# A change to a kernel

A Trainium2 kernel in Tile. Each change is traced through the code before it is run; then its result is given, and at the end why.

## The inputs

From the reference program:

~~~python
D_MODEL = 2048
BATCH = 1
SEQ = 256
DEPTH = 2
GRID_W = 64
CTX_LEN = 256
N_MIXERS = 3
EXPAND = 2
D_BRANCH = EXPAND * D_MODEL
FNET_GROUPS = 16
FNET_GROUP_DIM = D_BRANCH // FNET_GROUPS
ATTN_HEAD_DIM = 64
ATTN_Q_HEADS = D_BRANCH // ATTN_HEAD_DIM
ATTN_KV_HEADS = 8
ATTN_GROUP = ATTN_Q_HEADS // ATTN_KV_HEADS
WINDOW = 128
ATTN_BLOCK = 128
ROPE_BASE = 10000.0
GMLP_CHUNK = 128
GMLP_GROUPS = 16
GMLP_GROUP_DIM = D_BRANCH // GMLP_GROUPS
EPS = 1e-6
NEG_INF = -1e30
kernel_name = 'hybrid_fnet_swa_gmlp_prefix_dit'
_drawn_inputs = setup_inputs
def setup_inputs(seed: int = 0) -> dict:
    key = jax.random.key(seed)
    ks = jax.random.split(key, 18)
    n_of = [len(range(m, DEPTH, N_MIXERS)) for m in range(N_MIXERS)]
    kvw2 = 2 * ATTN_KV_HEADS * ATTN_HEAD_DIM
    def nrm(k, shape, s):
        return jax.random.normal(k, shape, jnp.float32) * s
    return {
        'x': nrm(ks[0], (BATCH, SEQ, D_MODEL), 1.0),
        'c': nrm(ks[1], (BATCH, D_MODEL), 1.0),
        'ctx': nrm(ks[2], (BATCH, CTX_LEN, D_MODEL), 1.0),
        'c_ctx': nrm(ks[3], (D_MODEL,), 1.0),
        'norm_g': 1.0 + nrm(ks[4], (DEPTH, D_MODEL), 0.02),
        'ada_w': nrm(ks[5], (DEPTH, D_MODEL, 3 * D_MODEL), 0.5 * D_MODEL ** -0.5),
        'ada_b': nrm(ks[6], (DEPTH, 3 * D_MODEL), 0.02),
        'w_out': nrm(ks[7], (DEPTH, D_BRANCH, D_MODEL), D_BRANCH ** -0.5),
        'fnet_w_in': nrm(ks[8], (n_of[0], D_MODEL, 2 * D_BRANCH), D_MODEL ** -0.5),
        'fnet_w_mix': nrm(ks[9], (n_of[0], FNET_GROUPS, FNET_GROUP_DIM, FNET_GROUP_DIM), FNET_GROUP_DIM ** -0.5),
        'attn_w_in': nrm(ks[10], (n_of[1], D_MODEL, 2 * D_BRANCH + kvw2), D_MODEL ** -0.5),
        'attn_sink': nrm(ks[11], (n_of[1], ATTN_Q_HEADS), 0.5),
        'gmlp_w_in': nrm(ks[12], (n_of[2], D_MODEL, 3 * D_BRANCH), D_MODEL ** -0.5),
        'gmlp_w_s': nrm(ks[13], (n_of[2], GMLP_GROUPS, GMLP_CHUNK, GMLP_CHUNK), GMLP_CHUNK ** -0.5),
        'gmlp_b_s': 1.0 + nrm(ks[14], (n_of[2], GMLP_GROUPS, GMLP_CHUNK), 0.02),
        'gmlp_ln_g': 1.0 + nrm(ks[15], (n_of[2], D_BRANCH), 0.02),
        'gmlp_ln_b': nrm(ks[16], (n_of[2], D_BRANCH), 0.02),
        'final_g': 1.0 + nrm(ks[17], (D_MODEL,), 0.02),
    }
def setup_inputs(seed=0):
    import zlib
    import numpy as np
    out = dict(_drawn_inputs(seed))
    spreads = {}
    factors = {'ctx': 4.084, 'norm_g': 8.0, 'ada_b': 4.499, 'attn_sink': 8.0, 'final_g': 2.823}
    for name, (base, spread) in spreads.items():
        noise = np.random.default_rng([zlib.crc32(name.encode()), seed]).standard_normal(out[name].shape)
        drawn = base * np.exp(spread * noise) if base else spread * noise
        out[name] = __import__('jax').numpy.asarray(drawn.astype(out[name].dtype))
    for name, factor in factors.items():
        out[name] = (out[name] * factor).astype(out[name].dtype)
    return out
~~~

## The kernel

This version passes the check below. Parts that the changes do not touch are left out, as marked.

~~~python
from contextlib import ExitStack, contextmanager, nullcontext
import numpy as np
import concourse.bass as bass
import concourse.tile as tile
from concourse import mybir
from concourse._compat import with_exitstack
from concourse.masks import make_identity
F32 = mybir.dt.float32
F32R = mybir.dt.float32r
F16 = mybir.dt.float16
BF16 = mybir.dt.bfloat16
AF = mybir.ActivationFunctionType
ALU = mybir.AluOpType
AX = mybir.AxisListType
P = 128
D = 2048
KT = D // P
DB = 4096
NB = DB // P
N = 256
G = 16
GD = 256
EPS = 1e-6
PS = 32768.0
@with_exitstack
def tile_dit(ctx: ExitStack, tc: tile.TileContext, a: dict, out: bass.AP):
    nc = tc.nc
    V, S, PE, GP = nc.vector, nc.scalar, nc.tensor, nc.gpsimd
    const = ctx.enter_context(tc.tile_pool(name="const", bufs=1))
    rawp = ctx.enter_context(tc.tile_pool(name="raw", bufs=3))
    wsp = ctx.enter_context(tc.tile_pool(name="ws", bufs=6))
    actp = ctx.enter_context(tc.tile_pool(name="act", bufs=33))
    pp = ctx.enter_context(tc.tile_pool(name="ps", bufs=8, space=bass.MemoryType.PSUM))
    dram = ctx.enter_context(tc.tile_pool(name="dram", bufs=1, space=bass.MemoryType.DRAM))
    def psum():
        return pp.tile([P, 512], F32, tag="ps", name="ps")
    def raw(src, q=None):
        t = rawp.tile([P, D], F32, tag="raw", name="raw")
        n = src.shape[-1]
        last_dma[0] = (q or nc.sync).dma_start(t[:, :n], src).ins
        return t
    last_dma = [None]
    def act(dt=F32):
        return actp.tile([P, 512], dt, tag="act", name="act")
    def cload(name, shape, q=None, pool=const):
        t = pool.tile(shape, F32, tag=name, name=name)
        (q or nc.gpsimd).dma_start(t, a[name])
        return t
    last_cast, last_sub = [None], [None]
    def split(h, l, src):
        last_cast[0] = S.copy(h, src).ins
        last_sub[0] = V.tensor_tensor(l, src, h.bitcast(F32), op=ALU.subtract).ins
    def half_split(t, i):
        h = wsp.tile([P, 1024], F32R, tag="ws", name="wh")
        l = wsp.tile([P, 1024], F32R, tag="ws", name="wl")
        split(h, l, t[:, i * 1024 : (i + 1) * 1024])
        return h, l
    def ws_split(t):
        return [half_split(t, i) for i in range(2)]
    def mm3(o, wh, wl, xh, xl, start, stop):
        PE.matmul(o, wh, xh, start=start, stop=False)
        PE.matmul(o, wh, xl, start=False, stop=False)
        return PE.matmul(o, wl, xh, start=False, stop=stop).ins
    def rsqrt(pool, src, w, tag, ahead=None, high=None):
        v = pool.tile([P, w], F32, tag=tag + "v", name=tag + "v")
        t = pool.tile([P, w], F32, tag=tag + "s", name=tag + "s")
        r = pool.tile([P, w], F32, tag=tag + "r", name=tag + "r")
        if ahead is None:
            V.tensor_scalar(v, src, 1.0 / D, EPS, op0=ALU.mult, op1=ALU.add)
        else:
            V.tensor_scalar(v, ahead, 1.0 / D, EPS, op0=ALU.mult, op1=ALU.add)
            V.scalar_tensor_tensor(v, src, 1.0 / D, v, op0=ALU.mult, op1=ALU.add).ins
        pow_end[0] = GP.tensor_tensor(r, v, mhalf[:, 0:w], op=ALU.pow).ins
        V.tensor_tensor(t, r, r, op=ALU.mult)
        V.scalar_tensor_tensor(t, t, -0.5, v, op0=ALU.mult, op1=ALU.mult)
        if high is not None:
            V.scalar_tensor_tensor(high, t, 1.5, r, op0=ALU.add, op1=ALU.mult)
        V.scalar_tensor_tensor(r, t, 1.5, r, op0=ALU.add, op1=ALU.mult)
        return r
    ident = const.tile([P, P], F32, name="ident")
    make_identity(nc, ident)
    ones = const.tile([P, 1], F32, name="ones")
    GP.memset(ones, 1.0)
    mhalf, pow_end = const.tile([P, 4], F32, name="mhalf"), [None]
    GP.memset(mhalf, -0.5)
    def bcast_rows(r4, dst):
        o = psum()
        for t in range(4):
            PE.matmul(o[:, t * P : (t + 1) * P], r4[:, t : t + 1].broadcast_to([P, P]), ident, start=True, stop=True)
        S.copy(dst, o)
    gs0 = const.tile([P, KT, 2], F32, name="gs0")
    sh0 = const.tile([P, KT, 2], F32, name="sh0")
    gt0 = const.tile([P, KT, 2], F32, name="gt0")
    gs1 = const.tile([P, KT, 2], F32, name="gs1")
    sh1 = const.tile([P, KT, 2], F32, name="sh1")
    gt1 = const.tile([P, KT, 1], F32, name="gt1")
# ... lines 97 to 101 left out
    def load_uh(g, kh, ld=raw, *until):
        return ld(a["wu"][g, kh], *until)[:, : 8 * 2 * 127].rearrange("p (k s c) -> p k s c", k=8, s=2)
    def fold_uh(v, g, kh):
        m = wsp.tile([P, 8, 127], F32, tag="ws", name="wm")
        fold_end[0] = V.tensor_tensor(m, v[:, :, 0, :], v[:, :, 1, :], op=ALU.subtract).ins
        if g < 2:
            t = wsp.tile([P, 8, 127], F32, tag="ws", name="wp")
# ... lines 109 to 116 left out
    def split_part(nm, t):
        l = wfp.tile([P, 8, 127], F32R, tag="wf", name=f"w{nm}l")
        h = wfp.tile([P, 8, 127], F32R, tag="wf", name=f"w{nm}h")
        split(h, l, t)
        return h, l
    def split_uh(v, m):
        return {"m": split_part("m", m), "p": split_part("p", v)}
    lay0 = ctx.enter_context(ExitStack())
    adap = lay0.enter_context(tc.tile_pool(name="ada", bufs=1))
    r_bc = adap.tile([P, 512], F32, name="r_bc")
    c32 = adap.tile([P, KT, 32], F32, name="c32")
    GP.memset(c32, 0.0)
    V.tensor_copy(c32[:, :, 0:2], cc)
    hx = []
    us = ctx.enter_context(ExitStack())
    sta = ctx.enter_context(ExitStack())
    std = ctx.enter_context(ExitStack())
    sx = sta.enter_context(tc.tile_pool(name="sx", reuse_waits="tile", bufs=1))
    with tc.tile_pool(name="st", reuse_waits="tile", bufs=1, side="right") as st:
        xn = [sx.tile([P, D], F32, name=f"xn{t}") for t in range(4)]
        for t in range(4):
            nc.sync.dma_start(xn[t], a["x2"][t * P : (t + 1) * P, :])
        ss = st.tile([P, 4], F32, name="ss")
        rr = st.tile([P, 4], F32, name="rr")
        f0 = st.tile([P, KT, 2], F32, name="f0")
        sh16 = st.tile([P, KT, 2], F32, name="sh16")
        dump = st.tile([P, D], F32, tag="raw2", name="dump", bufs=2)
        sxd = std.enter_context(tc.tile_pool(name="sxd", reuse_waits="tile", bufs=1, side="right"))
        dm = sxd.tile([P, 2, N], F32, name="dm")
        nc.scalar.dma_start(dm, a["dmat"])
        dh = sxd.tile([P, 4, N], F32R, name="dh")
        dl = sxd.tile([P, 4, N], F32R, name="dl")
        for t in range(4):
# ... lines 150 to 152 left out
            V.tensor_scalar(dh[:, t], dm[:, t % 2], rr[:, t : t + 1], None, op0=ALU.mult)
            V.scalar_tensor_tensor(dl[:, t], dm[:, t % 2], rr[:, t : t + 1], dh[:, t].bitcast(F32), op0=ALU.mult, op1=ALU.subtract)
        ring = [["raw", -1] for _ in range(3)] + [["raw2", -1], ["raw2", 0]] + [["raw3", -1] for _ in range(2)]
        def raw_st(src, until, slots=7, kind=None):
            slot = min([r for r in ring[:slots] if kind in (None, r[0])], key=lambda r: r[1])
            slot[1] = until
            if slot[0] == "raw":
                return raw(src)
            t = (st if slot[0] == "raw2" else sxd).tile([P, D], F32, tag=slot[0], name=slot[0], bufs=2)
            nc.sync.dma_start(t[:, : src.shape[-1]], src)
            return t
        pe_end = [None]
        @contextmanager
        def pe_next():
            with tc.issue_after(pe_end[0]) if pe_end[0] else nullcontext():
                yield
# ... lines 169 to 171 left out
        def ada_tile(i):
            nb, which, kg = i // 8, 1 - i // 4 % 2, i % 4
            t = raw_st(a["awp"][which, nb, kg], i / 2)
            if kg == 0:
                oa[0] = psum()
            for j in range(4):
                with pe_next():
                    r = PE.matmul(oa[0][j * 32 : (j + 1) * 32, :], c32[:, kg * 4 + j, :], t[:, j * 512 : (j + 1) * 512], start=kg == 0, stop=kg == 3)
            pe_end[0] = r.ins
        def ada_rows():
            rows = st.tile([P, 512], F32, tag="rows", name="rows")
            rows_end[0] = S.copy(rows, oa[0]).ins
            return rows
        def ada_fin(nb, which, rows):
            o2 = psum()
            with pe_next():
                for j in range(4):
                    r = PE.transpose(o2[:, j * P : (j + 1) * P], rows[:, j * P : (j + 1) * P], ident)
            pe_end[0] = r.ins
            kq = slice(nb * 4, nb * 4 + 4)
            dst = (sh0, gs0)[which][:, kq, :]
            V.tensor_reduce(dst, o2.rearrange("p (a j s) -> p a s j", a=4, j=4)[:, :, 0:2, :], axis=AX.X, op=ALU.add)
            V.tensor_tensor(dst, dst, adab[:, 0, which, kq], op=ALU.add)
            if which:
                V.scalar_tensor_tensor(dst, dst, 1.0, ng[:, 0, kq], op0=ALU.add, op1=ALU.mult)
        def fix_f0(nb):
            kq = slice(nb * 4, nb * 4 + 4)
            V.tensor_scalar(sh16[:, kq], sh0[:, kq], 16.0, None, op0=ALU.mult)
            V.tensor_tensor(f0[:, kq], f0[:, kq], gs0[:, kq], op=ALU.mult)
            V.tensor_tensor(f0[:, kq], f0[:, kq], sh16[:, kq], op=ALU.add)
            for k in range(nb * 4, nb * 4 + 4):
                h, l = hx[k]
                V.tensor_copy(h[:, :, 0], f0[:, k, :])
                f0_end[0] = V.tensor_tensor(l[:, :, 0], f0[:, k, :], h[:, :, 0].bitcast(F32), op=ALU.subtract).ins
        xs, od = {}, {}
        def x_split(nb, ss_=(0, 1)):
            for s in ss_:
                hl = [wsp.tile([P, 1024], F32R, tag="ws", name=n_) for n_ in ("xh", "xl")]
                for t in range(2):
                    h, l = (w[:, t * 512 : (t + 1) * 512] for w in hl)
                    x = xn[s * 2 + t][:, nb * 512 : (nb + 1) * 512]
                    if nb:
                        split(h, l, x)
                    else:
                        V.tensor_copy(h, x)
                        V.tensor_tensor(l, x, h.bitcast(F32), op=ALU.subtract)
                    xs[nb, s * 2 + t] = (h, l)
        def dft_unit(k, ss_=(0, 1)):
            nb, j = k // 4, k % 4
            if k not in od:
                od[k] = psum()
            q = slice(j * P, (j + 1) * P)
            for s, tt in [(s, tt) for s in ss_ for tt in range(2)]:
                t = s * 2 + tt
                h, l = xs[nb, t]
                with pe_next():
                    r = mm3(od[k][:, s * N : (s + 1) * N], h[:, q], l[:, q], dh[:, t, :], dl[:, t, :], tt == 0, tt == 1)
            pe_end[0] = r
        def evac_dft(k):
            o = od.pop(k)
            r = act()
            S.copy(r, o)
            V.tensor_copy(f0[:, k, :], o[:, 0::N])
            hx.append(r)
        scale_end, scale_act = [None], [None]
        def scale_hx(k):
            r = hx[k]
            h, l = act(F32R), act(F32R)
            for s in range(2):
                q = slice(s * N, (s + 1) * N)
                scale_act[0] = S.activation(h[:, q], r[:, q], AF.Copy, scale=gs0[:, k, s : s + 1]).ins
                scale_end[0] = V.scalar_tensor_tensor(l[:, q], r[:, q], gs0[:, k, s : s + 1], h[:, q].bitcast(F32), op0=ALU.mult, op1=ALU.subtract).ins
            hx[k] = (h.rearrange("p (s j) -> p s j", s=2), l.rearrange("p (s j) -> p s j", s=2))
# ... lines 245 to 261 left out
        def sp_step(k):
            if k == 0:
                ou[0]["s"] = psum()[0:32, 0:260].rearrange("p (s j) -> p s j", s=2)
            h, l = hx[k]
            q = slice(k * 32, (k + 1) * 32)
            return mm3(ou[0]["s"], sph[:, q], spl[:, q], h[:, :, 0:130], l[:, :, 0:130], k == 0, k == KT - 1)
# ... lines 268 to 274 left out
        def fill_pe(n):
            for _ in range(n):
                g, nm, k = fill.pop(0)
                with pe_next():
                    r = sp_step(k) if nm == "s" else u_step(g, nm, k)
            pe_end[0] = r
# ... lines 281 to 332 left out
        wfp = us.enter_context(tc.tile_pool(name="wfp", reuse_waits="tile", bufs=8))
# ... lines 334 to 344 left out
        ua = us.enter_context(tc.tile_pool(name="ua", reuse_waits="tile", bufs=2))
        m_end = [None] * 3
        def load_m(g):
            m = ua.tile([P, 2, GD], F32, tag="m", name="m", bufs=1)
            nc.scalar.dma_start(m, a["wm"][g])
            mt = wsp.tile([P, 2, GD], F32, tag="ws", name="mt")
            lr = ua.tile([P, 2, GD], F32R, tag="ml", name="ml")
            mh = ua.tile([P, 2, GD], F32R, tag="mh", name="mh")
# ... lines 353 to 364 left out
            pqh = ua.tile([P, 512], F32R, tag="pqh", name="pqh")
            pql = ua.tile([P, 512], F32R, tag="pql", name="pql")
            split(pqh, pql, o)
            sp = ua.tile([96, GD], F32R, tag="sp", name="sp")
# ... lines 369 to 371 left out
        cst = ua.tile([P, 4, P], F32, name="cst", bufs=1)
        nc.scalar.dma_start(cst, a["cst"])
        ch = ua.tile([P, 4, P], F32R, name="ch", bufs=1)
        cl = ua.tile([P, 4, P], F32R, name="cl", bufs=1)
        mk = cload("mk", [96, G], nc.scalar, adap)
        wsr = wsp.tile([P, 512], F32, tag="ws", name="wsr")
# ... lines 378 to 390 left out
        spw = wsp.tile([P, 1024], F32R, tag="ws", name="spw")
# ... lines 392 to 424 left out
        def split_ws(nm, t):
            l = wsp.tile([P, 8, 127], F32R, tag="ws", name=f"w{nm}l")
            h = wsp.tile([P, 8, 127], F32R, tag="ws", name=f"w{nm}h")
            split(h, l, t)
            return h, l
        def fold_2(kh, nm):
            v = v2[kh]
            if nm == "p":
                V.tensor_tensor(v[:, :, 0, :], v[:, :, 0, :], v[:, :, 1, :], op=ALU.add)
                return
            m = wsp.tile([P, 8, 127], F32, tag="ws", name="wm")
            fold_end[0] = V.tensor_tensor(m, v[:, :, 0, :], v[:, :, 1, :], op=ALU.subtract).ins
            return m
# ... lines 438 to 478 left out
    fd = [dram.tile([P, 512], F32, name=f"fd{b}") for b in range(NB)]
    up = us.enter_context(tc.tile_pool(name="up", reuse_waits="tile", bufs=2))
# ... lines 481 to 483 left out
    def after_evac(g):
        with tc.issue_after(evacs[g][0]), tc.issue_after(evacs[g][1]):
            yield
    asp = up.tile([96, 2, 130], F32R, name="asp", bufs=1)
    for g in range(G):
# ... lines 489 to 512 left out
        if g == 0:
            am = []
            for i in range(2):
                mh = up.tile([P, 2, P], F32R, name=f"mh{i}", bufs=1)
                ml = up.tile([P, 2, P], F32R, name=f"ml{i}", bufs=1)
# ... lines 518 to 532 left out
        def part(xs, ks=range(KT)):
            for nm, c0, c1 in xs:
                if nm not in oa:
                    oa[nm] = psum()[0:127, 0 : 2 * (c1 - c0)].rearrange("p (s j) -> p s j", s=2)
            for k in ks:
                for nm, c0, c1 in xs:
                    wh, wl = w[k // 8][nm]
                    h, l = hx[k]
                    r = mm3(oa[nm], wh[:, k % 8, :], wl[:, k % 8, :], h[:, :, c0:c1], l[:, :, c0:c1], k == 0, k == KT - 1)
            return r
# ... lines 543 to 563 left out
        ph = up.tile([127, 2, 130], F32R, tag="aph", name="aph")
        pl = up.tile([127, 2, 130], F32R, tag="apl", name="apl")
        split(ph, pl, oa["p"])
        evacs.append((last_cast[0], last_sub[0]))
        def mix(g=g, mh=mh, ml=ml, ph=ph, pl=pl, pqh=pqh, pql=pql, sp=sp):
            for db in range(2):
# ... lines 570 to 575 left out
                gcv = gc[:, 0:260].rearrange("p (s j) -> p s j", s=2)
                PE.matmul(gcv, sp[:, q], asp, start=True, stop=False)
                mm3(gcv, pqh[0:127, q], pql[0:127, q], ph, pl, False, True)
                gsb = up.tile([P, 2, P], F32, tag="gsb", name="gsb")
                S.copy(gsb, gv)
                ft = up.tile([P, 2, N], F32, tag="ft", name="ft")
                V.tensor_tensor(ft[:, :, 0:128], gcv[:, :, 0:128], gsb, op=ALU.subtract)
                ft_end[0] = V.tensor_tensor(ft[:, :, 129:256], gcv[:, :, 1:128], gsb[:, :, 1:128], op=ALU.add).ins
                if g == G - 3:
                    ft_end[1] = ft_end[0]
                ft_end[2] = S.copy(ft[:, :, 128:129], gcv[:, :, 128:129]).ins
                (nc.gpsimd if 0 < g < G - 2 else nc.scalar).dma_start(fd[g * 2 + db], ft.rearrange("p s j -> p (s j)"))
        if g == G - 1:
            mix()
    us.close()
    def ada_done(i):
        layer, which, dst = ((0, 2, gt0), (1, 1, gs1), (1, 0, sh1), (1, 2, gt1))[i]
        ns = dst.shape[-1]
        V.tensor_tensor(acc[:, i, 0:2, :, 0:ns], acc[:, i, 0:2, :, 0:ns], acc[:, i, 2:4, :, 0:ns], op=ALU.add)
        V.tensor_tensor(dst, acc[:, i, 0, :, 0:ns], acc[:, i, 1, :, 0:ns], op=ALU.add)
        V.tensor_tensor(dst, dst, adab[:, layer, which, :, 0:ns], op=ALU.add)
        if (layer, which) == (1, 1):
            V.scalar_tensor_tensor(dst, dst, 1.0, ng[:, 1], op0=ALU.add, op1=ALU.mult)
    def ada_jobs():
        for pieces in ((0,), (1, 2, 3)):
            for kh in range(2):
                cb = adap.tile([P, 2, 1024], F32, tag="cb", name="cb")
                with tc.issue_after(hs_end[2]):
                    nc.gpsimd.dma_start(cb, a["crow"][:, kh].broadcast_to([P, 2, 1024]))
                with tc.issue_after(hs_end[1]):
                    S.activation(cb, cb, AF.Silu)
# ... lines 607 to 620 left out
    adat = lay0.enter_context(tc.tile_pool(name="adat", bufs=1))
    junk = adat.tile([P, 512], F32, name="junk")
    acc = adat.tile([P, 4, 4, KT, 2], F32, name="acc")
    with tc.tile_pool(name="yp", reuse_waits="tile", bufs=32) as ypool:
        ys = []
        for b in range(NB):
            y = ypool.tile([P, 512], F32, tag="y", name="y")
# ... lines 628 to 630 left out
        def make_hs(k):
            xt = act()
            hs_end[2] = nc.gpsimd.dma_start(xt, a["xT"][:, k, :]).ins
            h, l = act(F32R), act(F32R)
            for s in range(2):
                q = slice(s * N, (s + 1) * N)
                t = xt[:, q]
                with tc.issue_after(ft_end[1]):
                    V.scalar_tensor_tensor(t, t, gs0[:, k, s : s + 1], r_bc[:, q], op0=ALU.mult, op1=ALU.mult)
                hs_end[1] = S.activation(h[:, q], t, AF.Identity, bias=sh0[:, k, s : s + 1]).ins
                hs_end[0] = V.scalar_tensor_tensor(l[:, q], t, sh0[:, k, s : s + 1], h[:, q].bitcast(F32), op0=ALU.add, op1=ALU.subtract).ins
            hs.append((h, l))
        with tc.tile_pool(name="zp", reuse_waits="tile", bufs=2) as zp:
            def z_out(b, o):
                y = ys[b]
                z = zp.tile([P, 512], F32, tag="z", name="z")
                S.activation(z, o, AF.Silu)
                V.tensor_tensor(y, y, z, op=ALU.mult)
                if b >= 4:
                    with tc.issue_after(hs_end[0]) if b < 8 else nullcontext():
                        for _ in range(2 if b in (10, 17, 24) else 1):
                            next(ada)
# ... lines 653 to 684 left out
        def y_split0(i):
            for j in range(2):
                h, l = act(F32R), act(F32R)
                split(h, l, ys[i % 16 * 2 + j])
                yy[i, j] = (h, l)
        def evac0(k, o):
            t = xin.pop(0)
            t2 = act()
            for s in range(2):
                q = slice(s * N, (s + 1) * N)
# ... lines 695 to 704 left out
        def row_sums(i):
            for t in range(4):
                st_end[0] = PE.matmul(sums[i // 2][:, (i % 2 * 4 + t) * 64 : (i % 2 * 4 + t + 1) * 64], sqs[i][:, t * P : (t + 1) * P], ones.broadcast_to([P, 64]), start=True, stop=True).ins
        xin, sq_end, st_end, sums = [], [None], [None], []
        identr = act(F32R)[:, 0:P]
        S.copy(identr, ident)
        ada_rate = {2: 2, 4: 2, 6: 2, 14: 0, 15: 0, 16: 0, 25: 2, 26: 2, 27: 2, 28: 2, 29: 0, 30: 0, 31: 0}
        y_split0(0)
        for i in range(32):
# ... lines 714 to 722 left out
            if kg >= 12:
                for k in range(sw * 8 + (kg - 12) * 2, sw * 8 + (kg - 12) * 2 + 2):
                    t = act()
                    nc.gpsimd.dma_start(t, a["xT"][:, k, :])
                    xin.append(t)
# ... lines 728 to 742 left out
    x1d = dram.tile([2, P, D], F32, name="x1d")
    gated = dram.tile([1, D], F32, name="gated")
    def x1_turn(tb, c):
        o = psum()
        for j in range(4):
            PE.transpose(o[:, j * P : (j + 1) * P], x1[c * 4 + j][:, tb * P : (tb + 1) * P], ident)
        t = act()
        S.copy(t, o)
        nc.sync.dma_start(x1d[tb, :, c * 512 : (c + 1) * 512], t)
    sums.append(psum())
    for i in (2, 3):
        row_sums(i)
    ssum = [const.tile([P, 4], F32, name=f"ssum{i}") for i in range(2)]
    for d, b in zip(ssum, sums):
        V.tensor_reduce(d, b.rearrange("p (i t c) -> p t i c", i=2, t=4)[:, :, :, 0], axis=AX.X, op=ALU.add)
    r4h = const.tile([P, 4], F32R, name="r4h")
    r4l = const.tile([P, 4], F32R, name="r4l")
    r4 = rsqrt(const, ssum[1], 4, "q", ssum[0], r4h)
    V.tensor_tensor(r4l, r4, r4h.bitcast(F32), op=ALU.subtract)
    r_bc1 = act()
    with tc.issue_after(st_end[0]):
        o = psum()
        PE.transpose(o[0:KT, 0:P], gt1.rearrange("p k s -> p (k s)"), ident)
        gr = const.tile([KT, P], F32, name="gr")
        S.copy(gr, o[0:KT, 0:P])
        with tc.issue_after(pow_end[0]):
            nc.gpsimd.dma_start(gated.rearrange("o (k p) -> (o k) p", p=P), gr)
        for c, tb in ((0, 0), (0, 1), (1, 0), (1, 1), (2, 0)):
            x1_turn(tb, c)
    r_ps = [psum()[:, 0:N] for _ in range(2)]
    for t in range(4):
        for i, rp in enumerate((r4h, r4l)):
            bc_end = PE.matmul(r_ps[t // 2][:, t % 2 * P : (t % 2 + 1) * P], rp[:, t : t + 1].broadcast_to([P, P]), identr, start=i == 0 and t % 2 == 0, stop=i == 1 and t % 2 == 1).ins
    with tc.issue_after(bc_end):
        x1_turn(1, 2)
    lay0.close()
    l1c = ctx.enter_context(tc.tile_pool(name="l1c", reuse_waits="tile", bufs=1))
    rope = cload("rope", [P, 2, 2, 64], pool=l1c)
    mask = cload("mask", [P, 2, 512], pool=l1c)
    sink = cload("sink", [P, 64], pool=l1c)
    nsink = l1c.tile([P, 64], F32, name="nsink")
    V.tensor_scalar(nsink, sink, -1.0, None, op0=ALU.mult)
    V.tensor_scalar(sink, sink, -float(np.log(PS)), None, op0=ALU.add)
    def roped(dst, src, tb, pool, tag="rt", eng=V):
        t2 = pool.tile([P, 512], F32, tag=tag, name="rt")
        sv = src.rearrange("p (h d) -> p h d", d=64)
        eng.tensor_tensor(dst.rearrange("p (h d) -> p h d", d=64), sv, rope[:, 0, tb, :].unsqueeze(1).broadcast_to([P, 8, 64]), op=ALU.mult)
        s4 = src.rearrange("p (h a t i) -> p h a t i", a=2, t=2, i=16)
        t4 = t2.rearrange("p (h a t i) -> p h a t i", a=2, t=2, i=16)
        sn = rope[:, 1, tb, :].rearrange("p (a t i) -> p a t i", a=2, t=2)
        for t in range(2):
            eng.tensor_tensor(t4[:, :, :, t, :], s4[:, :, :, 1 - t, :], sn[:, :, t, :].unsqueeze(1).broadcast_to([P, 8, 2, 16]), op=ALU.mult)
        eng.tensor_tensor(dst, dst, t2, op=ALU.add)
    with tc.tile_pool(name="h1", reuse_waits="tile", bufs=16) as h1p:
        hx1 = []
        v01, vlo = [], []
        kT = []
        with tc.tile_pool(name="kvp", reuse_waits="tile", bufs=2) as kvp:
            hc1 = []
            for k in range(KT):
                hx = h1p.tile([P, 512], F32R, tag="h1", name="h1")
                hc = kvp.tile([P, 512], F32R, tag="h1c", name="h1c", bufs=16)
                t = kvp.tile([P, 512], F32, tag="ht", name="ht")
                for s, h in ((0, hx), (1, hc)):
                    q = slice(s * N, (s + 1) * N)
                    V.scalar_tensor_tensor(t[:, q], x1[k][:, q], gs1[:, k, s : s + 1], r_bc1[:, q] if k else r_ps[s], op0=ALU.mult, op1=ALU.mult)
                    a_ = S.activation(h[:, 0:N], t[:, q], AF.Identity, bias=sh1[:, k, s : s + 1]).ins
                    if s == 0:
                        a_end = a_
                    e = V.scalar_tensor_tensor(h[:, N : 2 * N], t[:, q], sh1[:, k, s : s + 1], h[:, 0:N].bitcast(F32), op0=ALU.add, op1=ALU.subtract).ins
                if k == 0:
                    h_end = [e] + [S.copy(r_bc1[:, i * N : (i + 1) * N], r_ps[i]) for i in range(2)]
                    with tc.issue_after(bc_end), tc.issue_after(a_end):
                        x1_turn(0, 3)
                        x1_turn(1, 3)
                hx1.append(hx)
                hc1.append(hc)
            o = [[psum() for _ in range(2)] for _ in range(4)]
            for kg in range(8):
                with tc.issue_after(h_end[0]), tc.issue_after(sq_end[0]):
                    w = ws_split(raw(a["wkv"][kg])) if kg else [w0, half_split(wr, 1)]
                for j in range(2):
                    k = kg * 2 + j
                    wh, wl = w[j]
                    for tb in range(4):
                        h = (hx1, hc1)[tb // 2][k]
                        c = (tb % 2) * P
                        for kv in range(2):
                            q = slice(kv * 512, (kv + 1) * 512)
                            mm3(o[tb][kv], h[:, c : c + P], h[:, N + c : N + c + P], wh[:, q], wl[:, q], k == 0, k == KT - 1)
            kr = []
            for tb in range(4):
                src = o[tb][1].rearrange("p (h d) -> p h d", d=64)
                va, vb = (actp.tile([P, 8, P], BF16, tag="act", name="v") for _ in range(2))
                rest = act()
                rv = rest.rearrange("p (h d) -> p h d", d=64)
                S.copy(va[:, :, 0:64], src)
                V.tensor_tensor(rv, src, va[:, :, 0:64], op=ALU.subtract)
                S.copy(va[:, :, 64:128], rv)
                GP.memset(vb[:, :, 64:128], 0.0)
                GP.tensor_tensor(vb[:, :, 0:64], rv, va[:, :, 64:128], op=ALU.subtract)
                v01.append(va)
                vlo.append(vb)
                t = kvp.tile([P, 512], F32, tag="kr", name="kr", bufs=4)
                if tb < 2:
                    roped(t, o[tb][0], tb, kvp)
                else:
                    S.copy(t, o[tb][0])
                kr.append(t)
            for hp in range(4):
                o = psum()
                for tb in range(4):
                    PE.transpose(o[:, tb * P : (tb + 1) * P], kr[tb][:, hp * P : (hp + 1) * P], ident)
                t = act()
                S.copy(t, o)
                kT.append(t)
        y1 = []
        raw1, fin = [None], []
        oA, curw, kg1, yh = [], [None], [0], []
        with tc.tile_pool(name="at", reuse_waits="tile", bufs=2) as at:
            kk, qq, obs, szs = {}, {}, {}, {}
            defer = []
            def w1_next():
                n = kg1[0]
                kg1[0] += 1
                if n % 2 == 0:
                    raw1[0] = raw(a["wo1a"][n // 2])
                return half_split(raw1[0], n % 2)
            def y_split(k):
                if 16 <= k < 24:
                    t = act(F32R)
                else:
                    t = (h1p if k < 16 else fin[0]).tile([P, 512], F32R, tag="h1" if k < 16 else "ys", name="ys", bufs=16)
                split(t[:, 0:N], t[:, N : 2 * N], y1[k // 2][:, (k % 2) * N : (k % 2 + 1) * N])
                yh.append(t)
            def o1_step(k, os_, wh, wl):
                while len(yh) <= min(k + 4, NB - 1) and (len(yh) < 24 or fin):
                    y_split(len(yh))
                for tb in range(2):
                    mm3(os_[tb], yh[k][:, tb * P : (tb + 1) * P], yh[k][:, N + tb * P : N + (tb + 1) * P], wh, wl, k == 0, k == NB - 1)
            slot = [0]
            def prep_kk(hk):
                kkh = at.tile([P, 512], F32R, tag="kkh", name="kkh")
                kkl = at.tile([P, 512], F32R, tag="kkl", name="kkl")
                b = (hk % 2) * 64
                src = kT[hk // 2][b : b + 64, :]
                for c in (0, 64):
                    S.copy(kkh[c : c + 64, :], src)
                for c in (0, 64):
                    GP.tensor_tensor(kkl[c : c + 64, :], src, kkh[b : b + 64, :].bitcast(F32), op=ALU.subtract)
                kk[hk] = (kkh, kkl)
            def finish_q(hk, oq):
                qr = []
                for tb in range(2):
                    t = act()
                    if hk == 0:
                        roped(t, oq[tb], tb, actp, "act")
                    else:
                        t0 = act()
                        S.copy(t0, oq[tb])
                        roped(t, t0, tb, actp, "act", GP)
                    qr.append(t)
                if hk:
                    prep_kk(hk)
                for p2 in range(2):
                    defer.append((slot[0], lambda p2=p2: q_turn(hk, p2, qr)))
            def q_turn(hk, p2, qr):
                o = psum()
                for pr in range(2):
                    for tb in range(2):
                        c = (p2 * 2 + pr) * P
                        PE.transpose(o[:, (pr * 2 + tb) * P : (pr * 2 + tb + 1) * P], qr[tb][:, c : c + P], ident)
                qa = at.tile([P, 512], F32R, tag="qa", name="qa", bufs=3)
                qb = at.tile([P, 512], F32R, tag="qb", name="qb", bufs=3)
                S.copy(qa[0:64, :], o[0:64, :])
                S.copy(qb[64:128, :], o[64:128, :])
                V.tensor_tensor(qa[64:128, :], o[0:64, :], qa[0:64, :].bitcast(F32), op=ALU.subtract)
                V.tensor_tensor(qb[0:64, :], o[64:128, :], qb[64:128, :].bitcast(F32), op=ALU.subtract)
                qq[hk, p2] = (qa, qb)
            def units():
                order = [("q", 0)]
                for hk in range(8):
                    if hk < 7:
                        order.append(("q", hk + 1))
                    order += [("z", b) for b in range(hk * 4, hk * 4 + 4)]
                for kind, n in order:
                    if kind == "q":
# ... lines 930 to 942 left out
            def prep(u):
                kind, n, i, _ = u
                if kind == "o":
                    if i == 1:
                        return None
                    return w1_next()
                src = (kind, n, i // 2)
                if src not in raws1:
                    raws1[src] = raw(a["wq"][n, i // 2] if kind == "q" else a["wz1"][n])
                return half_split(raws1[src], i % 2)
            ready = {}
            def emit_unit():
# ... lines 955 to 959 left out
                if pos[0] + 1 < len(ulist):
                    ready[pos[0] + 1] = prep(ulist[pos[0] + 1])
                w = ready.pop(pos[0])
                pos[0] += 1
                kind, n, i, o = u
# ... lines 965 to 985 left out
                else:
                    if i == 0:
                        o.append(psum())
                    for k in range(i * 8, i * 8 + 8):
                        q = slice((k % 8) * P, (k % 8 + 1) * P)
                        for part in (0, 1) if k < KT - 1 else (1, 0):
                            if part == 0:
                                PE.matmul(o[0], wh[:, q], hx1[k], start=k == 0, stop=k == KT - 1)
                            else:
                                PE.matmul(o[0][:, 0:N], wl[:, q], hx1[k][:, 0:N], start=False, stop=False)
                    if i == 1:
                        th = at.tile([P, N], F32, tag="th", name="th", bufs=3)
                        zs = at.tile([P, N], F32, tag="zs", name="zs", bufs=1)
                        S.copy(zs, o[0][:, N : 2 * N])
                        V.tensor_tensor(zs, o[0][:, 0:N], zs, op=ALU.add)
                        S.activation(th, zs, AF.Tanh, scale=0.5)
                        V.scalar_tensor_tensor(th, th, 1.0, zs, op0=ALU.add, op1=ALU.mult)
                        szs[n] = th
                        emit_y(n)
            ydone = set()
            def emit_y(blk):
                if blk not in szs or (blk, 1) not in obs or blk in ydone:
                    return
                ydone.add(blk)
                if blk % 2 == 0:
                    y1.append(act())
                V.scalar_tensor_tensor(y1[blk // 2][:, (blk % 2) * N : (blk % 2 + 1) * N], obs[blk, 1], 0.5 / PS, szs.pop(blk), op0=ALU.mult, op1=ALU.mult)
            def stage_s(i):
                hk, blk, hh = i // 8, i // 2, i % 2
                p2, pr = (blk % 4) // 2, blk % 2
                kkh, kkl = kk[hk]
                q2 = qq[hk, p2][hh]
                pt = [at.tile([P, 512], F32, tag="p", name="p", bufs=3) for _ in range(2)]
                mx = at.tile([P, 2], F32, tag="mx", name="mx")
                sm = at.tile([P, 2], F32, tag="sm", name="sm")
                es = at.tile([P, 2], F32, tag="es", name="es")
                so = []
                for tb in range(2):
                    o = psum()
                    st = q2[:, (pr * 2 + tb) * P : (pr * 2 + tb + 1) * P]
                    PE.matmul(o, st, kkh, start=True, stop=False)
                    PE.matmul(o, st, kkl, start=False, stop=True)
                    V.tensor_tensor_reduce(o, o, mask[:, tb, :], -0.125, nsink[:, i : i + 1], ALU.add, ALU.min, mx[:, tb : tb + 1])
                    so.append(o)
                for tb in range(2):
                    S.activation(pt[tb], so[tb], AF.Exp, bias=mx[:, tb : tb + 1], scale=-1.0, accum_out=sm[:, tb : tb + 1])
                S.activation(es, mx, AF.Exp, bias=sink[:, i : i + 1])
                V.scalar_tensor_tensor(sm, sm, 1.0 / PS, es, op0=ALU.mult, op1=ALU.add)
                V.reciprocal(sm, sm)
                ft = at.tile([P, 8, 2, P], F16, tag="ft", name="ft", bufs=3)
                for tb in range(2):
                    f = at.tile([P, 1024], F16, tag="f", name="f", bufs=3)
                    S.activation(f[:, 0:512], pt[tb], AF.Copy, scale=sm[:, tb : tb + 1])
                    V.scalar_tensor_tensor(f[:, 512:1024], pt[tb], sm[:, tb : tb + 1], f[:, 0:512], op0=ALU.mult, op1=ALU.subtract)
                    nc.sync.dma_start_transpose(ft[:, :, tb, :], f)
                return ft
            def stage_o(i, ft):
                hk, blk, hh = i // 8, i // 2, i % 2
                oo = psum()
                for kb in range(4):
                    fh, fl = (ft[:, j, :, :].rearrange("p t q -> p (t q)") for j in (kb, 4 + kb))
                    PE.matmul(oo[:, 0:N], v01[kb][:, hk, :], fh, start=kb == 0, stop=False)
                    PE.matmul(oo[:, 0:N], v01[kb][:, hk, :], fl, start=False, stop=False)
                    PE.matmul(oo[:, 0:N], vlo[kb][:, hk, :], fh, start=False, stop=kb == 3)
                if hh == 0:
                    obs[blk, 0] = at.tile([P, N], F32, tag="ob", name="ob", bufs=4)
                ob = obs[blk, 0]
                t = at.tile([64, N], F32, tag="ot", name="ot", bufs=1)
                S.copy(t, oo[64:128, 0:N])
                V.tensor_tensor(ob[hh * 64 : hh * 64 + 64, :], oo[0:64, 0:N], t, op=ALU.add)
                if hh == 1:
                    obs[blk, 1] = ob
                    emit_y(blk)
            first = 10
            for i in range(first):
                emit_unit()
                if i >= 8 and defer:
                    defer.pop(0)[1]()
            def filler():
                j = slot[0]
                slot[0] += 1
                emit_unit()
                if defer and defer[0][0] + 2 < j:
                    defer.pop(0)[1]()
            pts = {}
            for i in range(66):
                if i % 8 == 0:
                    while defer:
                        defer.pop(0)[1]()
                if i < 64:
                    pts[i] = stage_s(i)
                filler()
                if i >= 2:
                    stage_o(i - 2, pts.pop(i - 2))
                filler()
        with tc.tile_pool(name="fin", reuse_waits="tile", bufs=1) as fp:
            fin.append(fp)
            gbc = fp.tile([P, D], F32, name="gbc")
            nc.gpsimd.dma_start(gbc, gated.broadcast_to([P, D]))
            x2 = []
            for tb in range(2):
                x2.append([act() for _ in range(4)])
                for c in range(4):
                    nc.gpsimd.dma_start(x2[tb][c], x1d[tb, :, c * 512 : (c + 1) * 512])
            fg = fp.tile([P, D], F32, name="fg")
            nc.gpsimd.dma_start(fg, a["fg"].broadcast_to([P, D]))
            ss = fp.tile([P, 9], F32, name="ss")
            sum_end = [None]
            def evac(tb, cb, o, c0=0, c1=512, col=None, square=True):
                col = tb * 4 + cb if col is None else col
                q, qx = slice(cb * 512 + c0, cb * 512 + c1), slice(c0, c1)
                t, x = act()[:, 0 : c1 - c0], x2[tb][cb][:, qx]
                V.tensor_tensor(t, o[:, qx], gbc[:, q], op=ALU.mult)
                sum_end[0] = V.tensor_tensor(x, x, t, op=ALU.add).ins
                if square:
                    S.activation(t, x, AF.Square, accum_out=ss[:, col : col + 1])
                if cb < 3:
                    GP.tensor_tensor(x, x, fg[:, q], op=ALU.mult)
            for k in range(12, NB, 2):
                w = w1_next()
# ... lines 1106 to 1123 left out
            def step(k, tb, wh, wl, q=slice(0, 512), first=0, last=NB - 1):
                mm3(o[tb][:, q], yh[k][:, tb * P : (tb + 1) * P], yh[k][:, N + tb * P : N + (tb + 1) * P], wh[:, q], wl[:, q], k == first, k == last)
            def finish(tb):
                s2, v, t2, r = (fp.tile([P, 1], F32, tag=n_, name=n_, bufs=2) for n_ in ("s2", "fv", "ft", "fr"))
# ... lines 1128 to 1131 left out
                last = ss[:, tb * 4 + n : tb * 4 + n + 1]
                GP.tensor_tensor(v, last, s2, op=ALU.add)
                GP.tensor_tensor(r, v, mhalf[:, 0:1], op=ALU.pow)
                V.tensor_tensor(t2, r, r, op=ALU.mult)
                V.scalar_tensor_tensor(t2, t2, -0.5 * D**0.5, v, op0=ALU.mult, op1=ALU.mult)
                V.scalar_tensor_tensor(r, t2, 1.5 * D**0.5, r, op0=ALU.add, op1=ALU.mult)
                wide = rawp.tile([P, D], F32, tag="raw", name="wide")
                for c, c0, c1 in ((2, 0, 256), (0, 0, 512), (2, 256, 512), (3, 0, 512), (1, 0, 512)):
# ... lines 1140 to 1150 left out
                    else:
                        S.activation(t, t, AF.Copy, scale=r)
                    (nc.scalar if tb and c == 1 else nc.sync).dma_start(out[tb * P : (tb + 1) * P, q], t)
            held = []
            for kg in range(8):
# ... lines 1156 to 1158 left out
                else:
                    w = []
                    for i in range(2):
                        if kg * 2 + i < 13:
                            for j in range(2):
                                h, l = act(F32R), act(F32R)
                                split(h, l, t[:, (i * 2 + j) * 512 : (i * 2 + j + 1) * 512])
                                w.append((h, l))
# ... lines 1167 to 1177 left out
            for k, w in held[:-4]:
                step(k, 1, *w, last=NB - 5)
            evac(1, 3, o[1], square=False)
            for h in range(2):
                q = slice(h * 256, h * 256 + 256)
# ... lines 1183 to 1187 left out
def _perm():
    j = np.arange(N)
    return np.where(j <= 128, j, 384 - j)
# ... lines 1191 to 1221 left out
def _layout(i):
    ac = np.ascontiguousarray
    perm = _perm()
    m = _tables()
    x, ctx = i["x"][0], i["ctx"][0]
    xp = np.concatenate([x[perm], ctx[perm]], 0)
    m["x2"] = xp
    m["xT"] = ac(xp.T.reshape(KT, P, 512).transpose(1, 0, 2))
# ... lines 1230 to 1238 left out
    u = wf[:, :DB].reshape(2, 8, P, G, GD)
    ab = np.stack([u[..., 1:128], u[..., 255:128:-1]], -2)
    m["wu"] = ac(ab.transpose(3, 0, 2, 1, 4, 5).reshape(G, 2, P, 8 * 2 * 127))
    sp = np.concatenate([wf[:, :DB].reshape(KT, P, G, GD)[..., 0], wf[:, :DB].reshape(KT, P, G, GD)[..., 128]], -1)
    m["wsp"] = ac(sp.transpose(1, 0, 2).reshape(P, KT * 32))
    wm = i["fnet_w_mix"][0]
    wa = np.concatenate([wm[:, 1:128], wm[:, 0:1]], 1)
# ... lines 1246 to 1264 left out
_OUT = (N, D)
def kernel(**inputs):
    import concourse.bacc as bacc
    from concourse.bass_utils import run_bass_kernel_spmd
    inputs = {k: np.asarray(v) for k, v in inputs.items()}
    arrays = _layout(inputs)
    nc = bacc.Bacc("TRN2", target_bir_lowering=False, num_devices=1)
    aps = {k: nc.dram_tensor(f"in_{k}", v.shape, F32, kind="ExternalInput").ap() for k, v in arrays.items()}
    out = nc.dram_tensor("out_0", _OUT, F32, kind="ExternalOutput").ap()
    with tile.TileContext(nc, schedule_with_timeline_sim=True) as tc:
        tile_dit(tc, aps, out)
    r = run_bass_kernel_spmd(nc, [{f"in_{k}": v for k, v in arrays.items()}], core_ids=[0])
    return r.results[0]["out_0"][np.argsort(_perm())][None]
~~~

## The check

Each version is built for the chip and then run in the instruction-level simulator with its race detector on. The run must end, and the outputs must be finite and agree with the reference within bounds. A version can fail by a data race, a semaphore race, a deadlock, NaN or inf, wrong values, a read of memory that it has not written, or a refusal by the build. The simulator fills memory that was never written with NaN and refuses most reads of bytes that still belong to an earlier tile. Tile gives a tile its slot at its first write; tiles of one tag take their slots in the order in which the code first writes them, while other ready work may be reordered; a deadlock over slots is found when the kernel is built.

## Change 1, to the kernel above

~~~diff
--- before.py
+++ after.py
@@ -8,7 +8,6 @@
 F32 = mybir.dt.float32
 F32R = mybir.dt.float32r
 F16 = mybir.dt.float16
-BF16 = mybir.dt.bfloat16
 AF = mybir.ActivationFunctionType
 ALU = mybir.AluOpType
 AX = mybir.AxisListType
@@ -22,6 +21,7 @@
 GD = 256
 EPS = 1e-6
 PS = 32768.0
+I32 = mybir.dt.int32
 @with_exitstack
 def tile_dit(ctx: ExitStack, tc: tile.TileContext, a: dict, out: bass.AP):
     nc = tc.nc
@@ -29,7 +29,7 @@
     const = ctx.enter_context(tc.tile_pool(name="const", bufs=1))
     rawp = ctx.enter_context(tc.tile_pool(name="raw", bufs=3))
     wsp = ctx.enter_context(tc.tile_pool(name="ws", bufs=6))
-    actp = ctx.enter_context(tc.tile_pool(name="act", bufs=33))
+    actp = ctx.enter_context(tc.tile_pool(name="act", bufs=32))
     pp = ctx.enter_context(tc.tile_pool(name="ps", bufs=8, space=bass.MemoryType.PSUM))
     dram = ctx.enter_context(tc.tile_pool(name="dram", bufs=1, space=bass.MemoryType.DRAM))
     def psum():
@@ -777,6 +777,8 @@
         x1_turn(1, 2)
     lay0.close()
     l1c = ctx.enter_context(tc.tile_pool(name="l1c", reuse_waits="tile", bufs=1))
+    oner = l1c.tile([P, P], F32R, name="oner")
+    S.activation(oner, ident, AF.Identity, bias=1.0, scale=0.0)
     rope = cload("rope", [P, 2, 2, 64], pool=l1c)
     mask = cload("mask", [P, 2, 512], pool=l1c)
     sink = cload("sink", [P, 64], pool=l1c)
@@ -795,7 +797,8 @@
         eng.tensor_tensor(dst, dst, t2, op=ALU.add)
     with tc.tile_pool(name="h1", reuse_waits="tile", bufs=16) as h1p:
         hx1 = []
-        v01, vlo = [], []
+        v01, vs = [], []
+        dsc = h1p.tile([P, 8], F32, name="dsc", bufs=1)
         kT = []
         with tc.tile_pool(name="kvp", reuse_waits="tile", bufs=2) as kvp:
             hc1 = []
@@ -832,17 +835,10 @@
                             mm3(o[tb][kv], h[:, c : c + P], h[:, N + c : N + c + P], wh[:, q], wl[:, q], k == 0, k == KT - 1)
             kr = []
             for tb in range(4):
-                src = o[tb][1].rearrange("p (h d) -> p h d", d=64)
-                va, vb = (actp.tile([P, 8, P], BF16, tag="act", name="v") for _ in range(2))
-                rest = act()
-                rv = rest.rearrange("p (h d) -> p h d", d=64)
-                S.copy(va[:, :, 0:64], src)
-                V.tensor_tensor(rv, src, va[:, :, 0:64], op=ALU.subtract)
-                S.copy(va[:, :, 64:128], rv)
-                GP.memset(vb[:, :, 64:128], 0.0)
-                GP.tensor_tensor(vb[:, :, 0:64], rv, va[:, :, 64:128], op=ALU.subtract)
-                v01.append(va)
-                vlo.append(vb)
+                t, ab = act(), act(F32R)
+                S.copy(t, o[tb][1])
+                S.activation(ab, o[tb][1], AF.Abs)
+                vs.append((t, ab))
                 t = kvp.tile([P, 512], F32, tag="kr", name="kr", bufs=4)
                 if tb < 2:
                     roped(t, o[tb][0], tb, kvp)
@@ -856,6 +852,30 @@
                 t = act()
                 S.copy(t, o)
                 kT.append(t)
+            l1 = psum()
+            for tb in range(4):
+                PE.matmul(l1, oner, vs[tb][1], start=tb == 0, stop=tb == 3)
+            l1s, up_, ex = act(), act(), act(I32)
+            V.tensor_scalar(l1s, l1, 2.0**-96, None, op0=ALU.max)
+            V.tensor_scalar(ex, l1s.bitcast(I32), 23, None, op0=ALU.logical_shift_right)
+            V.tensor_scalar(up_.bitcast(I32), ex, -1.0, 268.0, op0=ALU.mult, op1=ALU.add)
+            V.tensor_scalar(up_.bitcast(I32), up_.bitcast(I32), 23, None, op0=ALU.logical_shift_left)
+            V.tensor_scalar(ex, ex, -30.0, None, op0=ALU.add)
+            dn = wsp.tile([P, 8, 2, 64], F32, tag="ws", name="dn")
+            V.tensor_scalar(dn.bitcast(I32), ex.rearrange("p (h d) -> p h d", d=64).unsqueeze(2).broadcast_to([P, 8, 2, 64]), 23, None, op0=ALU.logical_shift_left)
+            for half in range(2):
+                o = psum()
+                for j in range(4):
+                    PE.transpose(o[:, j * P : (j + 1) * P], dn[:, half * 4 + j].rearrange("p c d -> p (c d)"), ident)
+                V.tensor_copy(dsc[:, half * 4 : half * 4 + 4], o[:, 0::P])
+            for tb in range(4):
+                t = vs[tb][0]
+                va = actp.tile([P, 8, P], F16, tag="act", name="v")
+                tv = t.rearrange("p (h d) -> p h d", d=64)
+                V.tensor_tensor(t, t, up_, op=ALU.mult)
+                S.copy(va[:, :, 0:64], tv)
+                GP.tensor_tensor(va[:, :, 64:128], tv, va[:, :, 0:64], op=ALU.subtract)
+                v01.append(va)
         y1 = []
         raw1, fin = [None], []
         oA, curw, kg1, yh = [], [None], [0], []
@@ -1009,7 +1029,7 @@
                 ydone.add(blk)
                 if blk % 2 == 0:
                     y1.append(act())
-                V.scalar_tensor_tensor(y1[blk // 2][:, (blk % 2) * N : (blk % 2 + 1) * N], obs[blk, 1], 0.5 / PS, szs.pop(blk), op0=ALU.mult, op1=ALU.mult)
+                V.scalar_tensor_tensor(y1[blk // 2][:, (blk % 2) * N : (blk % 2 + 1) * N], obs[blk, 1], dsc[:, blk // 4 : blk // 4 + 1], szs.pop(blk), op0=ALU.mult, op1=ALU.mult)
             def stage_s(i):
                 hk, blk, hh = i // 8, i // 2, i % 2
                 p2, pr = (blk % 4) // 2, blk % 2
@@ -1045,8 +1065,7 @@
                 for kb in range(4):
                     fh, fl = (ft[:, j, :, :].rearrange("p t q -> p (t q)") for j in (kb, 4 + kb))
                     PE.matmul(oo[:, 0:N], v01[kb][:, hk, :], fh, start=kb == 0, stop=False)
-                    PE.matmul(oo[:, 0:N], v01[kb][:, hk, :], fl, start=False, stop=False)
-                    PE.matmul(oo[:, 0:N], vlo[kb][:, hk, :], fh, start=False, stop=kb == 3)
+                    PE.matmul(oo[:, 0:N], v01[kb][:, hk, :], fl, start=False, stop=kb == 3)
                 if hh == 0:
                     obs[blk, 0] = at.tile([P, N], F32, tag="ob", name="ob", bufs=4)
                 ob = obs[blk, 0]
~~~

### Trace

1. The hunks, in diff order.
 - The `BF16` constant goes and `I32` comes.
 - `actp` falls from `bufs=33` to `bufs=32`. Every `act()` tile and every `tag="act"` tile, 2 KiB per partition each, shares this tag.
 - `oner` [128,128] F32R is added in `l1c` and written by a ScalarE activation.
 - `dsc` [128,8] F32 is added in `h1p`, and `vlo` becomes `vs`.
 - The V evacuation stores an F32 copy and an Abs in F32R, two act tiles per `tb`.
 - A new block after `kT` uses one psum tile for `l1`, the act tiles `l1s`, `up_` and `ex`, a `ws` tile `dn`, two psum tiles for transposes, and four F16 act tiles `va`.
 - `emit_y` scales by a column of `dsc`.
 - `stage_o` drops the `vlo` matmul and moves `stop` to the second one.

2. Names. `BF16` was used in the printed code only in the V block, which is replaced. The printed uses of `vlo` were in that block and in `stage_o`, and both are gone. `I32` is defined at module level before use. `ab` in the kernel is a new local of the function, and the `ab` of `_layout` is separate. No printed line is left with a dangling name.

3. `act` slots, layer 0 DFT. Does 32 suffice for every holder of the tag? `evac_dft(k)` does `r = act()`, then `hx.append(r)`. `scale_hx(k)` reads `r = hx[k]` and takes `h, l = act(F32R), act(F32R)`. It writes `h` by the ScalarE activation that reads `r`. It then writes `l` by `V.scalar_tensor_tensor(l[:, q], r[:, q], gs0..., h[:, q].bitcast(F32), ...)`.
 - For k=0, `r0`, `h0` and `l0` must coexist while the first write of `l0` reads `r0`. Afterwards two tiles remain for k=0.
 - At k=7, `h0..h6` and `l0..l6` make 14. With `r7`, `h7` and `l7` that is 17, plus any `r` already evacuated for later k.
 - At k=15, `h0..h14` and `l0..l14` make 30. With `r15`, `h15` and `l15` that is 33.

4. Could an early pair be free by k=15? `part` iterates `ks=range(KT)` by default, reads `h, l = hx[k]` and accumulates with `k == 0` as start and `k == KT - 1` as stop. Each group's sum thus needs all sixteen pairs. The loop is `for g in range(G)`, and each group splits `oa["p"]`. `hx[0]` is read again for g=1 and on to g=15, while a finished group needs `hx[15]`. `h0` and `l0` therefore cannot be released before `l15` is written. Some callers of these functions are in left-out lines, but the tuple unpacking in `part`, `sp_step` and `fix_f0` requires the pair form for every k.

5. Could `r15` give its slot to `l15`? A tile is released after all its accessors, and the instruction that first writes `l15` reads `r15`. The slot for `l15` must exist before that instruction runs, and `r15` cannot be released until after it. Neither can `h15`, which is an operand of the same instruction. With 33 slots the count fits exactly. With 32 the first write of `l15` waits for a release that depends on that write or on work after it. Different scheduling of independent work does not shrink this set.

6. The same count in `make_hs`: `xt = act()`, then `h, l = act(F32R), act(F32R)`. `l` is first written by an instruction reading `t = xt[:, q]` and `h`. `hs` keeps sixteen pairs, so at k=15 there are 30 + 3 = 33 tiles again. The z projection loop is partly left out, so how long each pair lives there is not printed in full. This second place agrees but is not needed.

7. Does the saving in the attention phase bear on this? Eight V tiles become four in `v01`, which lowers the later occupancy. The new phase holds 8 `vs` + 4 `kT` + 3 scale tiles + up to 4 `va`, 19 in all, once the `x1` tiles have been consumed. That fits 32. The saving comes long after layer 0 has needed 33 at once, so it does not help.

8. Exponent arithmetic. The clamp at 2^-96 gives `ex` >= 31. `up_` has biased exponent 268 - e, so its value is 2^(141-e). A column sum is below 2^(e-126), so |v| times `up_` stays below about 2^15, inside F16. `dn` has value 2^(e-157) and biased exponent e - 30, which is 1 at e=31. The product of the two scales is 2^-16, equal to `0.5 / PS` with PS = 2^15. The integers involved are far below 2^24, so the fp32 ALU handles them exactly. The shifts are bit operations on int32. How the builder encodes the immediate 23 is not something the Trainium skill says.

9. Layout of `dsc`. The transpose puts `dn[:, h]`, flattened as c*64+d, on partitions, so column j*128 of `o` holds head half*4+j. `o[:, 0::P]` picks four columns. In `emit_y`, `blk // 4` equals `hk = i // 8`, and both halves of `ob` belong to that KV head. The scale is right for each partition. `dsc` is fully written by the two half trips.

10. PSUM and engines. `l1` is [128,512] fp32, one bank, with start at tb=0 and stop at tb=3. The first `stage_o` matmul starts and the last at kb=3 stops, so the group closes. The GpSimd subtract reads only SBUF (`tv`, `va`). VectorE reads one PSUM input in `V.tensor_scalar(l1s, l1, ...)`. The PSUM page of the Trainium skill forbids GpSimd access and a second PSUM tensor input, and neither occurs here. Both `v01` and the `f` tiles are F16.

11. Space and neighbours. `act` gives back 2048 bytes per partition, `oner` adds 512 and `dsc` 32. `dn` is 8*2*64*4 = 4096 bytes, the size of the other large `ws` tiles. `oner` is read by the `l1` matmul after its activation, and Tile supplies that wait. Removing the `vb` memset and subtract removes only their own dependencies.

12. Weighing. The new V scaling is consistent in value, layout and rules. The reduced `bufs` is the fault: `scale_hx(15)` needs 33 simultaneous `act` tiles and 32 exist, on every schedule and before any of the new code. The forecast is a slot deadlock found while the kernel is built. The remaining doubt rests on the left-out lines around the calls.

Verdict before the run: it deadlocks (chance of passing: 5 in 100).

### Result

The version deadlocked.

~~~text
DeadlockException: Deadlock detected!
Tile m_1586 (needed by I-1587, InstDMACopy from kernel.py::349) is waiting for a slot of tag 'm' (without tag= or offset=, a tile's tag is its name) of pool 'ua' (bufs=1); all of that tag's slots are held by m_1494.
Tile act_1178 (needed by I-1180, InstTensorScalarPtr from kernel.py::243) is waiting for a slot of tag 'act' (without tag= or offset=, a tile's tag is its name) of pool 'act' (bufs=32); all of that tag's slots are held by act_1159, act_1160, act_1165, act_1166, act_1171, act_1172, act_1177, act_365, act_366, act_371, act_372, act_377, act_378, act_383, act_384, act_654, act_657, act_658, act_663, act_664, act_669, act_670, act_675, act_676, act_905, act_906, act_911, act_912, act_917, act_918, act_923, act_924.
Tile raw_1565 (needed by I-1566, InstDMACopy from kernel.py::40) is waiting for a slot of tag 'raw' (without tag= or offset=, a tile's tag is its name) of pool 'raw' (bufs=3); all of that tag's slots are held by raw_1253, raw_1271, raw_1560.
If the tiles on a line above must be live at the same time, raise bufs= for their tag or give some of them another tag.
  line 1293, in kernel: with tile.TileContext(nc, schedule_with_timeline_sim=True) as tc:
~~~

## Trying a fix

Steps 3 to 5 found it: act_1178 is `l15`, its `InstTensorScalarPtr` in `scale_hx` still reading `r15` and `h15`, and `bufs=32` is full. The 33rd slot must return; `oner` can borrow an `act` slot so that its separate 512 bytes do not come on top.

~~~diff
--- before.py
+++ after.py
@@ -30,5 +30,5 @@
     rawp = ctx.enter_context(tc.tile_pool(name="raw", bufs=3))
     wsp = ctx.enter_context(tc.tile_pool(name="ws", bufs=6))
-    actp = ctx.enter_context(tc.tile_pool(name="act", bufs=32))
+    actp = ctx.enter_context(tc.tile_pool(name="act", bufs=33))
     pp = ctx.enter_context(tc.tile_pool(name="ps", bufs=8, space=bass.MemoryType.PSUM))
     dram = ctx.enter_context(tc.tile_pool(name="dram", bufs=1, space=bass.MemoryType.DRAM))
@@ -778,6 +778,4 @@
     lay0.close()
     l1c = ctx.enter_context(tc.tile_pool(name="l1c", reuse_waits="tile", bufs=1))
-    oner = l1c.tile([P, P], F32R, name="oner")
-    S.activation(oner, ident, AF.Identity, bias=1.0, scale=0.0)
     rope = cload("rope", [P, 2, 2, 64], pool=l1c)
     mask = cload("mask", [P, 2, 512], pool=l1c)
@@ -853,4 +851,6 @@
                 S.copy(t, o)
                 kT.append(t)
+            oner = act(F32R)[:, 0:P]
+            S.activation(oner, ident, AF.Identity, bias=1.0, scale=0.0)
             l1 = psum()
             for tb in range(4):
~~~

With 33 slots `l15` can be written beside `r15`, `h15` and the thirty earlier tiles. The new block then holds at most about 20 `act` tiles, `oner` included. Against the passing kernel only the 32 bytes of `dsc` are added. Space could still be short by that little, since some tiles are not printed. The int32 shifts and F16 scaling have not yet run, so a hidden build or value fault is the main remaining risk. Chance of passing: 82 in 100.

The patched version passed the check.

The run confirms that the build, values and race checks pass with 33 `act` slots; the patched version was not run on a chip. It cures the fault and gives up the change's saving of one 2048-byte slot, while the new V scaling stays. The same line also serves the 33 tiles of `make_hs`. Restoring `bufs=33` with `oner` left in `l1c` was not tested, so whether its 512 bytes had to be saved is not proven.

## Why change 1 failed

Tiles that are live together need that many slots of their tag, and a tile that an instruction reads keeps its slot while that instruction writes another. The rule comes from the way Tile gives and releases slots, and the live ranges come from the code. Before the change `bufs=33` gave the `scale_hx` lines exactly the last slot they needed. The `m` and `raw` waits in the message are likely downstream of this one.

On a chip. The build stops while the instructions are being ordered, so no program exists and nothing reaches a chip.

The trace in hindsight. Steps 3 to 5 decided the case and hold. Step 4 noted that some callers are left out; the holders in the message settle that doubt. Step 6 named the same shortage in `make_hs`, resting on partly left-out lines. The failing build stopped earlier, and the patched version has 33 slots there too.

The new V scaling of steps 8 to 10 was not run in the failing version. The patched version keeps those lines, apart from the place of `oner`, and passes. The doubt in step 8 about how the immediate 23 is encoded is closed for the build and the simulator only.

To carry over. When a change lowers `bufs` of a tag shared across phases, count the tiles live at the peak of every phase, including the operands of the instruction that first writes the last tile. A saving in a later phase does not lower an earlier peak.
